# A change to a kernel

A Trainium2 kernel in raw Bass. Each change is traced through the code before it is run; then its result is given, and at the end why.

## The inputs

From the reference program:

~~~python
D_MODEL = 1024
BATCH = 1
SEQ = 256
DEPTH = 1
DEC_BATCH = 8
DEC_SEQ = 4
PAST_LEN = 2048
PAGE_SIZE = 128
LRU_WIDTH = D_MODEL
LRU_HEADS = 16
LRU_HEAD_DIM = LRU_WIDTH // LRU_HEADS
CONV_WIDTH = 4
LRU_C = 8.0
POOL_WIDTH = D_MODEL
POOL_WINDOWS = (2, 4, 8, 16)
POOL_GROUPS = len(POOL_WINDOWS)
POOL_GROUP_DIM = POOL_WIDTH // POOL_GROUPS
POOL_BUF = max(POOL_WINDOWS) - 1
N_EXPERTS = 32
TOP_K = 4
D_EXPERT = D_MODEL
SWIGLU_LIMIT = 7.0
SWIGLU_ALPHA = 1.702
PLE_DIM = 256
EPS = 1e-6
IN_COLS = LRU_WIDTH + POOL_WIDTH + 2 * D_MODEL
kernel_name = "hybrid_rglru_pool_moe_decode_step"
~~~

The reference program's inputs, by name, type and shape:

~~~text
x_prompt: float32 [1, 256, 1024]
x_sample: float32 [8, 4, 1024]
p_prompt: float32 [1, 1, 256, 256]
p_sample: float32 [1, 8, 4, 256]
state_lru_h: float32 [1, 8, 1024]
state_conv: float32 [1, 8, 3, 1024]
state_pool: float32 [1, 8, 15, 1024]
g_mix: float32 [1, 1024]
w_in: float32 [1, 1024, 4096]
conv_w: float32 [1, 4, 1024]
conv_b: float32 [1, 1024]
w_rg_a: float32 [1, 16, 64, 64]
b_rg_a: float32 [1, 1024]
w_rg_x: float32 [1, 16, 64, 64]
b_rg_x: float32 [1, 1024]
lru_lambda: float32 [1, 1024]
pool_w: float32 [1, 4, 256, 256]
pool_scale: float32 [1, 1024]
w_proj_a: float32 [1, 1024, 1024]
w_proj_b: float32 [1, 1024, 1024]
w_out: float32 [1, 1024, 1024]
g_moe: float32 [1, 1024]
w_router: float32 [1, 1024, 32]
b_router: float32 [1, 32]
w_gate_up: float32 [1, 32, 1024, 2048]
b_gate_up: float32 [1, 32, 2048]
w_down: float32 [1, 32, 1024, 1024]
b_down: float32 [1, 32, 1024]
g_ple: float32 [1, 1024]
w_ple_gate: float32 [1, 1024, 1024]
w_ple: float32 [1, 256, 1024]
g_ple_post: float32 [1, 1024]
g_final: float32 [1024]
~~~

## The kernel

This version passes the check below. Parts that the changes do not touch are left out, as marked.

~~~python
from contextlib import ExitStack
import concourse.bass as bass
from concourse import mybir
ALU = mybir.AluOpType
ACT = mybir.ActivationFunctionType
AX = mybir.AxisListType
F32 = mybir.dt.float32
BF16 = mybir.dt.bfloat16
I32 = mybir.dt.int32
U32 = mybir.dt.uint32
P = 128
D = 1024
KC = D // P
SEQ = 256
DB, DS = 8, 4
NTOK = SEQ + DB * DS
TT = 3
ROWS = [128, 128, 32]
TAIL = 48
CONV = 4
PB = 15
PG = 4
WIN = [2, 4, 8, 16]
HIST = DB * (PB + 1 + CONV - 1)
PLE = 256
EPS = 1e-6
NE = 32
TOPK = 4
CAP = 64
PASSES = -(-NTOK // CAP)
NCH = NE * PASSES
LIMIT, ALPHA = 7.0, 1.702
XA_W = (CONV - 1) + SEQ + DB * (CONV - 1 + DS)
# ... lines 34 to 40 stand in the diff
CHUNK_BANK = {"gate": 0, "hT": 0, "xT": 1, "up": 1, "x": 2, "out": 2}
B_S, B_Y = 3, [4, 5, 6]
PAIRS = NE // 2
GATE_LOADS, SMALL_LOADS = 4, 3
GU_PIECES, PIECES = KC // 2, KC // 2 + 2
BIAS_PARTS = 3
BIAS_ROWS = BIAS_PARTS * NE
V_GMIX, V_CW, V_CB, V_BRA, V_BRX, V_LAM, V_PS, V_GMOE, V_GPLE = 0, 8, 40, 48, 56, 64, 72, 80, 88
NVEC = 96
def front_pieces():
    uses, turn = [0] * SLOTS, {}
    for w, j, s in FRONT:
        turn[(w, j)] = (s, uses[s])
        uses[s] += 1
    return turn
# ... lines 56 to 63 stand in the diff
    def take(name, bank=None):
        if bank is None:
            bank = ring[at[0] % 4]
            at[0] += 1
        turns[name] = (bank, uses[bank])
        uses[bank] += 1
    for c in range(KC - 1):
        take(("uT", c), [0, 1, 2, 7, 3, 4, 5][c])
    take("vec0", 6)
    take("rstd", 6)
    take(("uT", KC - 1), 0)
    take("vec1", 6)
    at[0] = 1
# ... lines 77 to 91 stand in the diff
                take(("state", i, h))
        if w == "a":
            for t in range(TT):
                take(("pT", t))
        for c in range(KC):
            take((w, c))
    for t in range(TT):
        for half in range(2):
            take(("out", half, t))
        for h in range(2):
            if t:
                take(("xT", t - 1, h))
    take("logits")
    for h in range(2):
        take(("xT", TT - 1, h))
    take(("ple", 0, 0), 3)
    take(("ple", 0, 1), 4)
    take("rank")
    for i, name in enumerate([("ple", 2, 0), ("ple", 2, 1), ("ple", 1, 0), ("ple", 1, 1)]):
        take(name, 5 + i if i < 2 else 3 + i - 2)
    return turns, uses
def plan_tail():
    names = []
    for kind in ("x2T", "pg"):
        names += [(kind, t, h) for t in range(TT) for h in range(2)]
    return {name: (n % 8, n // 8) for n, name in enumerate(names)}
def chunk_turn(kind, n):
    turn = {"gate": 0, "hT": 1, "xT": 0, "up": 1, "x": -1, "out": 2}[kind]
    return CHUNK_BANK[kind], (max(0, 2 * n + turn) if isinstance(n, int) else n * 2 + turn)
# ... lines 121 to 124 left out
def hybrid_layer(nc, x_prompt, x_sample, p_prompt, p_sample, state_lru_h, state_conv, state_pool,
# ... lines 126 to 132 left out
    with ctx:
        def sb(name, shape, dt=F32):
            return ctx.enter_context(nc.sbuf_tensor(name, shape, dt))
        def sem(name):
            return ctx.enter_context(nc.semaphore(name))
        ps = ctx.enter_context(nc.psum_tensor("ps", [P, 8, 512], F32))
        ring = sb("ring", [P, SLOTS, KC, 512])
        x_tok = sb("x_tok", [P, TT, D])
        u_tok = sb("u_tok", [P, TT, D])
        work = sb("work", [P, 5, KC * NTOK])
        uT, ya, yb, ga, gb = (work[:, i, :].rearrange("p (c t) -> p c t", c=KC) for i in range(5))
        ident = sb("ident", [P, P])
        before = sb("before", [P, P], BF16)
# ... lines 146 to 148 left out
        gate_a = sb("gate_a", [P, KC, P])
# ... lines 150 to 158 left out
        hist_pool, hist_h, hist_conv = (hist[:, :, a:b] for a, b in
                                        ((0, DB * PB), (DB * PB, P), (P, HIST)))
        tail_a = sb("tail_a", [P, KC, TAIL])
        tail_b = sb("tail_b", [P, KC, TAIL])
        xa = sb("xa", [P, 2, 2 * XA_W])
        mixed = sb("mixed", [P, 2, NTOK])
        inv_count = sb("inv_count", [P, PB])
        stat = sb("stat", [P, 5, 4, TT])
        root_spare = sb("root_spare", [P, TT])
        sig_spare = sb("sig_spare", [P, TT])
        logits = sb("logits", [P, TT, NE])
# ... lines 170 to 173 left out
        chosen = sb("chosen", [P, TT, NE])
        member = sb("member", [P, TT, NE], BF16)
        comb = sb("comb", [P, TT, NE])
# ... lines 177 to 181 left out
        flat_u = u_tok[:].rearrange("p t d -> p (t d)")
        flat_x = x_tok[:].rearrange("p t d -> p (t d)")
        xc, r_, i_, a_ = (flat_u[:, k * 2 * XC_W:(k + 1) * 2 * XC_W].rearrange("p (c w) -> p c w", c=2)
                          for k in range(4))
        xb, s1, s2 = (flat_x[:, k * 2 * XB_W:(k + 1) * 2 * XB_W].rearrange("p (c w) -> p c w", c=2)
                      for k in range(3))
        raw_hist = work[:, 3, 0:D]
        raw_conv = work[:, 3, D:2 * D]
        raw_vec = work[:, 4, 0:P]
# ... lines 191 to 199 stand in the diff
        ple = flat_w[:, 5 * KC * NTOK - TT * D:5 * KC * NTOK].rearrange("p (t d) -> p t d", t=TT)
        g_post = gate_x[:].rearrange("p c w -> p (c w)")
# ... lines 202 to 209 stand in the diff
        up = flat_w[:, 1024:1536]
        sg = flat_w[:, 1536:2048]
        sel = flat_w[:, 2048:2048 + TT * CAP].rearrange("p (t s) -> p t s", s=CAP)
        hT = gate_a[:].rearrange("p c w -> p (c w)")[:, 0:KC * CAP].rearrange("p (c s) -> p c s", s=CAP)
        x_rows = gate_a[:].rearrange("p c w -> p (c w)")[:, 512:1024]
        used = poolw[:].rearrange("p a b c -> p (a b c)")
        o_pair = used[:, 0:D]
        sel_w = used[:, D:D + TT * P].rearrange("p (t s) -> p t s", t=TT)
        sel_wT = used[:, D + TT * P:D + 2 * TT * P].rearrange("p (t s) -> p t s", t=TT)
        old_hist = hist[:].rearrange("p c w -> p (c w)")
        onehot = old_hist[:, 0:TT * TOPK * NE].rearrange("p (t k e) -> p t k e", t=TT, k=TOPK)
        weighted = old_hist[:, 384:384 + TT * TOPK * NE].rearrange("p (t k e) -> p t k e", t=TT, k=TOPK)
# ... lines 222 to 227 left out
        landed = [sem(f"ring_landed{s}") for s in range(SLOTS)]
# ... lines 229 to 233 left out
        vec_landed = [sem(f"vec_landed{i}") for i in range(2)]
        hist_landed = sem("hist_landed")
        gates_landed = sem("gates_landed")
        small_landed = sem("small_landed")
# ... lines 238 to 245 stand in the diff
        decay_gated = sem("decay_gated")
        square_ready = sem("square_ready")
        mult_ready = sem("mult_ready")
        h_scanned = sem("h_scanned")
        ya_ready = sem("ya_ready")
        mixed_ready = sem("mixed_ready")
        merged_ready = sem("merged_ready")
        x_back = sem("x_back")
        state_stored = sem("state_stored")
# ... lines 255 to 263 left out
        bias_cast = sem("bias_cast")
        bias_rest = sem("bias_rest")
        bias_landed = sem("bias_landed")
# ... lines 267 to 284 left out
        roots = [sem(f"roots{g}") for g in range(5)]
        lam_set = sem("lam_set")
        stat_set = sem("stat_set")
# ... lines 288 to 290 left out
        def tok(t):
            return slice(t * P, t * P + ROWS[t])
# ... lines 293 to 295 left out
        def quarter(q):
            rows = ring[:, MOE_SLOT[q // 2], :, :].rearrange("p a b -> p (a b)").rearrange("p (k c) -> p k c", k=4)
# ... lines 298 to 300 left out
        def column_half(name):
            t, half = (name[2], name[1]) if name[0] == "out" else (name[1], name[2])
            at = ROWS[t] * half if t == TT - 1 else 0
            return slice(at, at + ROWS[t])
        def wait_filled(eng, name):
            bank, turn = turns[name]
            eng.wait_ge(filled[bank], turn + 1)
            return bank
# ... lines 309 to 332 left out
        class Chain:
# ... lines 334 to 341 left out
            def link(self, ins):
                self.need(self(ins))
        FRONT_IN = {"in": w_in[0], "a": w_proj_a[0], "b": w_proj_b[0], "out": w_out[0]}
# ... lines 345 to 347 left out
        def load_vectors(eng, part):
            for at, v in shares[part]:
                rows = v.rearrange("a (c p) -> (a c) p", p=P) if v is not conv_w \
                    else v.rearrange("a k (c p) -> (a k c) p", p=P)
                eng.dma_start(raw_vec[at:at + rows.shape[0], :], rows).then_inc(vec_landed[part], 16)
        block = ctx.enter_context(nc.Block())
        @block.sync
        def _(sp):
            def piece(dst_slot, src):
                return sp.dma_start(ring[:, dst_slot, :, :], src.rearrange("(k p) c -> p k c", p=P))
            def front_piece_used(w, j):
                bank, turn = turns[last_product(w, j)]
                sp.wait_ge(filled[bank], turn + 1)
            for t in range(2):
                sp.dma_start(x_tok[:, t, :], x_prompt[0, P * t:P * t + P, :]).then_inc(x_landed[t], 16)
            sp.dma_start(x_tok[0:32, 2, :], x_sample.rearrange("b t d -> (b t) d")).then_inc(x_landed[2], 16)
            def half_piece(k0):
                rows = FRONT_IN["in"][P * k0:P * k0 + 4 * P, 0:512].rearrange("(k p) c -> p k c", p=P)
                return sp.dma_start(ring[:, FRONT[0][2], k0:k0 + 4, :], rows)
# ... lines 367 to 379 stand in the diff
                    sp.dma_start(brouter[:], b_router[0:1, :].partition_broadcast(P)).then_inc(small_landed, 16)
                if s in holder:
                    front_piece_used(*holder[s])
                piece(s, FRONT_IN[w][:, 512 * j:512 * j + 512]).then_inc(landed[s], 16)
# ... lines 384 to 386 left out
            def piece_used(q, n):
                if q == GU_PIECES - 1 or q == PIECES - 1:
                    chunk_filled(sp, "up" if q < GU_PIECES else "out", n - 1)
                else:
                    sp.wait_ge(piece_used_up[q], n)
            def expert_piece(q, e):
                if q < GU_PIECES:
                    src = gu_rows[bass.ds(e * D + 2 * P * q, 2 * P), :].rearrange("(p k) c -> p (k c)", k=2)
                else:
                    src = dn_rows[bass.ds(e * D + 4 * P * (q - GU_PIECES), 4 * P), :] \
                        .rearrange("(p k) c -> p (k c)", k=4)
                sp.dma_start(whole_piece(q), src).then_inc(piece_landed[q], 16)
# ... lines 399 to 401 left out
            with sp.Fori(1, NE) as e:
# ... lines 403 to 405 left out
            sp.wait_ge(passes_ready, 1)
            passes = sp.value_load(passes_i[0:1, 0:1], min_val=1, max_val=PASSES)
            with sp.If(passes > 1):
                with sp.Fori(1, passes) as c:
                    with sp.Fori(0, NE) as e:
                        for q in range(PIECES):
                            piece_used(q, c * NE + e)
                            expert_piece(q, e)
            for q in range(4):
                piece_used(q // 2, passes * NE)
                sp.dma_start(quarter(q), w_ple_gate[0][256 * q:256 * q + 256, :]
                             .rearrange("(k p) c -> p k c", p=P)).then_inc(t_landed, 16)
            for t in range(TT):
                sp.wait_ge(y_ready, t + 1)
                dst = y_prompt[0, P * t:P * t + P, :] if t < 2 else y_sample.rearrange("b t d -> (b t) d")
                sp.dma_start(dst, y_tok[0:ROWS[t], t, :]).then_inc(y_stored, 16)
            sp.wait_ge(y_stored, 16 * TT)
        @block.gpsimd
        def _(pool):
            nc.gpsimd.memset(ident[:], 0.0).then_inc(pool_step, 1)
            nc.gpsimd.memset(before[:], 1.0).then_inc(pool_step, 1)
            pool.wait_ge(pool_step, 2)
            nc.gpsimd.affine_select(out=ident[:], in_=ident[:], compare_op=ALU.not_equal, fill=1.0, base=0,
                                    pattern=[[-1, P]], channel_multiplier=1).then_inc(consts_set, 1)
            nc.gpsimd.affine_select(out=before[:], in_=before[:], compare_op=ALU.is_gt, fill=0.0, base=0,
                                    pattern=[[1, P]], channel_multiplier=-1).then_inc(consts_set, 1)
            nc.gpsimd.memset(ones[:], 1.0).then_inc(consts_set, 1)
            nc.gpsimd.iota(iota_cap[:], pattern=[[1, CAP]], base=0, channel_multiplier=0,
                           allow_small_or_imprecise_dtypes=True).then_inc(consts_set, 1)
# ... lines 435 to 446 stand in the diff
            pool.dma_start(x_tok[0:32, 2, :], x_sample.rearrange("b t d -> (b t) d")).then_inc(x_back, 16)
            wait_filled(pool, ("gate", 3, 3))
            wait_filled(pool, ("pool", 3, 1))
            for t in range(2):
                pool.dma_start(p_tok[:, t, :], p_prompt[0, 0, P * t:P * t + P, :]).then_inc(p_landed, 16)
            pool.dma_start(p_tok[0:32, 2, :], p_sample[0].rearrange("b t d -> (b t) d")).then_inc(p_landed, 16)
            pool.dma_start(wple, w_ple[0].rearrange("(k p) c -> p k c", p=P)).then_inc(p_landed, 16)
# ... lines 454 to 459 stand in the diff
            stores = [
                (conv_prompt[0, 0], state_z[13:16, 0, :]),
                (pool_prompt[0, 0], state_z[1:16, 1, :]),
                (h_prompt[0], state_h[15:16, :]),
            ]
            for b in range(DB):
                at = 16 + DS * b
                stores += [(conv_sample[0, b], state_z[at + 1:at + DS, 0, :]),
                           (pool_sample[0, b, PB - DS:PB, :], state_z[at:at + DS, 1, :]),
                           (h_sample[0, b:b + 1, :], state_h[at + DS - 1:at + DS, :])]
# ... lines 470 to 479 stand in the diff
                .then_inc(g_last_landed, 16)
            pool.wait_ge(g_last_landed, 16)
            pool.wait_ge(g_post_landed, 16)
            pool.wait_ge(gain_landed, 16)
            pool.wait_ge(p_landed, 16 * 4)
        @block.tensor
        def _(pe):
# ... lines 487 to 491 left out
            def turn_block(bank, col, src, rows, width=P):
                return pe.transpose(ps[0:width, bank, col:col + rows], src, ident[0:rows, 0:rows])
            def product(name, pairs, out, ready=None):
                b = begin(name)
                for k, (lhs, rhs) in enumerate(pairs):
                    if ready is not None:
# ... lines 498 to 500 left out
            def wait_piece(w, j):
                s, turn = piece_turn[(w, j)]
                pe.wait_ge(landed[s], 16 * (turn + 1))
                return s
            def channel_block(name, s, c, rhs):
                col = (c % 4) * P
                if name == ("z", z_order()[0]):
                    b = begin(name)
                    for k in range(KC):
                        if k % 4 == 0:
                            pe.wait_ge(first_landed, 16) if k == 0 else pe.wait_ge(landed[s], 16)
# ... lines 512 to 518 left out
            def column_products(kind, t, rows, weights):
                names = [("out", h, t) if kind == "out" else (kind, t, h) for h in range(2)]
                if t < TT - 1:
                    for name, w in zip(names, weights):
                        product(name, list(zip(rows, w)), lambda b: ps[0:ROWS[t], b, :],
# ... lines 524 to 526 left out
                for k, row in enumerate(rows):
                    for name, w, b in zip(names, weights, banks):
                        mm = pe.matmul(ps[column_half(name), b, :], row, w[k], start=(k == 0),
                                       stop=(k == len(rows) - 1))
                        if k == len(rows) - 1:
                            mm.then_inc(filled[b], 1)
            pe.wait_ge(consts_set, 5)
# ... lines 534 to 538 left out
            for t in range(TT):
                pe.wait_ge(x_landed[t], 16)
                for c in range(KC - 1):
                    turn_input(c, t)
                if t == 1:
# ... lines 544 to 555 stand in the diff
                turn_input(KC - 1, t)
            def turn_histories():
                pe.wait_ge(hist_landed, 16 * 3)
                for i in range(3):
# ... lines 560 to 564 left out
            seen = {0}
            for n, c in enumerate(z_order()):
                s, _ = piece_turn[("in", c // 4)]
                if c // 4 not in seen:
# ... lines 569 to 581 stand in the diff
                    for i in range(2):
                        for q in range(2):
# ... lines 584 to 591 stand in the diff
                    for e in range(2):
                        product(("pool", g, e),
                                [(poolw[:, g, k, e * P:e * P + P], mixed[:, k, :]) for k in range(2)],
                                lambda b: ps[:, b, 0:NTOK])
            pe.wait_ge(ya_ready, PG)
# ... lines 597 to 603 left out
            turn_state(1, tail_b)
            wait_read(pe, ("pool", PG - 1, 0))
            wait_read(pe, ("pool", PG - 1, 1))
# ... lines 607 to 710 left out
            def weigh_down(n):
                b = CHUNK_BANK["out"]
                for j in range(2):
                    q = GU_PIECES + j
                    pe.wait_ge(piece_landed[q], n * 16 + 16)
                    for i in range(4):
                        at = D * i
# ... lines 718 to 730 left out
            pe.wait_ge(bias_cast, BIAS_PARTS)
# ... lines 732 to 773 left out
            for bank in B_Y:
                pe.wait_ge(emptied[bank], passes * NE + bank_uses[bank])
# ... lines 776 to 803 left out
        def _(act):
            step = Chain(act, act_step)
            load_vectors(act, 0)
            def square_sums(g, t, src, scratch):
                nc.scalar.activation(scratch[0:ROWS[t], :], src, ACT.Square,
                                     accum_out=stat[0:ROWS[t], g, 0, t:t + 1]).then_inc(squares[g], 1)
# ... lines 810 to 815 left out
            nc.scalar.activation(stat[:, 0, 2, :], stat[:, 0, 1, :], ACT.Sqrt).then_inc(roots[0], 1)
            b = wait_filled(act, "rstd")
            nc.scalar.copy(rstd_row, ps[:, b, 0:NTOK]).then_inc(emptied[b], 1)
# ... lines 819 to 831 left out
            def z_pool(p, i):
                c = 2 * p + i
                act.wait_ge(mixed_ready, p) if p else act.wait_ge(pads_set, 1)
                z_block(("z", 8 + c), xb[:, i, :], PB, hist_pool[:, c, :], tail_b[:, c, :])
            def lru_gates(p):
                if p:
                    act.wait_ge(h_scanned, p)
                for kind, dst, bias in ((0, r_, V_BRA), (1, i_, V_BRX)):
                    for i in range(2):
                        c = 2 * p + i
                        for q in range(2):
                            b = wait_filled(act, ("gate", p, 2 * i + q))
                            own = slice(64 * q, 64 * q + 64)
                            src = own if kind == 0 else slice(64 - 64 * q, 128 - 64 * q)
                            ins = nc.scalar.activation(dst[own, i, :], ps[src, b, 0:XC_W], ACT.Sigmoid,
                                                       bias=vec[own, bias + c:bias + c + 1])
# ... lines 848 to 861 left out
            def lru_mult(p):
                act.wait_ge(square_ready, p + 1)
                nc.scalar.activation(r_.rearrange("p c w -> p (c w)"), xa[:, p % 2, 0:2 * XC_W], ACT.Sqrt) \
                    .then_inc(mult_ready, 1)
            def lru_out(p):
                act.wait_ge(h_scanned, p + 1)
                for i in range(2):
                    nc.scalar.copy(ya[:, 2 * p + i, 0:SEQ], xc[:, i, 0:SEQ])
                    last = nc.scalar.copy(ya[:, 2 * p + i, SEQ:NTOK].rearrange("p (b t) -> p b t", b=DB),
                                          xc[:, i, SEQ:XC_W].rearrange("p (b w) -> p b w", b=DB)[:, :, CONV - 1:])
                last.then_inc(ya_ready, 1)
# ... lines 873 to 878 left out
            def z_gate(c):
                b = wait_filled(act, ("z", c))
                dst = ga[:, c - 16, :] if c < 24 else gb[:, c - 24, :]
                nc.scalar.activation(dst, ps[:, b, 0:NTOK], ACT.Sigmoid).then_inc(emptied[b], 1)
            for i in range(3):
                wait_read(act, ("hist", i))
            for p in range(4):
                z_lru(p, 0)
                if p:
                    lru_mult(p - 1)
                z_lru(p, 1)
                if p:
                    pool_out(p - 1)
# ... lines 892 to 904 stand in the diff
                    b = wait_filled(act, ("state", i, h))
                    dst = state_h[0:TAIL, 512 * h:512 * h + 512] if i == 2 else \
                        state_z[0:TAIL, i, 512 * h:512 * h + 512]
                    nc.scalar.copy(dst, ps[0:TAIL, b, :]).then_inc(emptied[b], 1)
            for t in range(TT):
                b = wait_filled(act, ("pT", t))
# ... lines 911 to 917 stand in the diff
                    act.wait_ge(bias_rest, i)
                nc.scalar.copy(bias_parts[0:rows, :], bias[0:rows, :]).then_inc(bias_cast, 1)
            for t in range(TT):
                for half in range(2):
                    wait_read(act, ("out", half, t))
                square_sums(1, t, x_tok[0:ROWS[t], t, :], u_tok[:, t, :])
                act.wait_ge(means[1], t + 1)
                nc.scalar.activation(stat[0:ROWS[t], 1, 2, t:t + 1], stat[0:ROWS[t], 1, 1, t:t + 1], ACT.Sqrt) \
                    .then_inc(roots[1], 1)
            for t in range(TT):
                act.wait_ge(top_ready, t + 1)
                nc.scalar.activation(wts[0:ROWS[t], t, 0:TOPK], top[0:ROWS[t], t, 0:TOPK], ACT.Exp,
                                     bias=wts[0:ROWS[t], t, 6:7],
# ... lines 931 to 949 left out
            nc.scalar.activation(stat[:, 2, 2, :], stat[:, 2, 1, :], ACT.Sqrt).then_inc(roots[2], 1)
# ... lines 951 to 955 left out
            with act.Fori(0, passes) as c:
                with act.Fori(0, PAIRS) as e2:
                    m = c * PAIRS + e2
                    for i in range(2):
                        n = m * 2 + i
                        chunk_read(act, "gate", n)
                        nc.scalar.activation(sg, gate, ACT.Sigmoid, scale=ALPHA).then_inc(sig_ready, 1)
# ... lines 963 to 968 left out
                        rows = o_pair[CAP * i:CAP * i + CAP, :]
                        nc.scalar.copy(rows[:, 0:512], ps[0:CAP, b, :])
                        nc.scalar.copy(rows[:, 512:1024], ps[CAP:2 * CAP, b, :]).then_inc(emptied[b], 1)
            for t in range(TT):
                for i in range(2 * TT):
                    if i // 2 == t:
                        bank, turn = pair_bank(i)
                        act.wait_ge(emptied[bank], passes * NE + (bank_uses[bank] + turn - 1))
# ... lines 977 to 980 left out
            nc.scalar.activation(stat[:, 3, 2, :], stat[:, 3, 1, :], ACT.Sqrt).then_inc(roots[3], 1)
            act.wait_ge(x2_squared, 1)
            for t in range(TT):
                R = ROWS[t]
                if t:
                    act.wait_ge(x3_ready, t)
                for half in range(2):
                    b = wait_tail_filled(act, ("pg", t, half))
                    nc.scalar.activation(sig[0:R, half, :], ps[column_half(("pg", t, half)), b, :], ACT.Sigmoid,
                                         scale=stat[0:R, 3, 3, t:t + 1]).then_inc(t_emptied[b], 1)
                nc.scalar.activation(root_spare[0:R, t:t + 1], stat[0:R, 3, 3, t:t + 1], ACT.Sqrt)
                act.wait_ge(x3_ready, t + 1)
                square_sums(4, t, x2[0:R, t, :], square_tail)
                act.wait_ge(means[4], t + 1)
                nc.scalar.activation(stat[0:R, 4, 2, t:t + 1], stat[0:R, 4, 1, t:t + 1], ACT.Sqrt) \
                    .then_inc(roots[4], 1)
                if t < TT - 1:
                    nc.scalar.activation(sig_spare[0:R, t:t + 1], stat[0:R, 3, 3, t:t + 1], ACT.Sigmoid)
        @block.vector
        def _(dve):
# ... lines 1001 to 1007 stand in the diff
                V.memset(inv_count[:, k:k + 1], 1.0 / (k + 1))
            step.link(V.memset(xa[:].rearrange("p b (c w) -> p (b c) w", c=2)[:, :, 0:CONV - 1], 0.0))
            def mean(g, rows, cols):
                V.tensor_scalar(stat[0:rows, g, 1, cols], stat[0:rows, g, 0, cols], 1.0 / D, EPS,
                                ALU.mult, ALU.add).then_inc(means[g], 1)
            dve.wait_ge(x_landed[1], 16)
            step.link(V.tensor_tensor(u_tok[:, 1, :], x_tok[:, 1, :], x_tok[:, 1, :], ALU.mult))
# ... lines 1015 to 1029 stand in the diff
                b = wait_filled(dve, ("uT", c))
                V.scalar_tensor_tensor(out=uT[:, c, :], in0=ps[:, b, 0:NTOK], scalar=vec[:, V_GMIX + c:V_GMIX + c + 1],
                                       in1=rstd_row, op0=ALU.mult, op1=ALU.mult).then_inc(emptied[b], 1)
            V.memset(xb[:, :, 0:PB], 0.0).then_inc(pads_set, 1)
# ... lines 1034 to 1036 left out
            for i in range(BIAS_PARTS):
                rows = slice(NE * i, NE * i + NE)
                V.tensor_copy(expert_col[rows, 0:NE], ident[rows, rows])
                V.tensor_copy(expert_col[rows, NE:NE + 1], ident[rows, NE * i:NE * i + 1])
# ... lines 1041 to 1047 left out
            step.link(V.tensor_scalar(L[0], lm, -1.0, None, ALU.mult))
            V.tensor_tensor(L[1], lm, L[0], ALU.max).then_inc(lam_abs, 1)
            step.link(V.tensor_scalar(L[3], L[0], 0.0, None, ALU.max))
            dve.wait_ge(lam_exp, 1)
            step.link(V.tensor_scalar(L[4], L[2], 2.0, None, ALU.add))
            step.link(V.reciprocal(L[5], L[4]))
            step.link(V.tensor_tensor(L[8], L[2], L[5], ALU.mult))
            step.link(V.tensor_tensor(L[9], L[8], L[8], ALU.mult))
            step.link(V.tensor_scalar(L[10], L[9], 1.0 / 17, None, ALU.mult))
            for m in range(15, 1, -2):
                step.link(V.scalar_tensor_tensor(out=L[10], in0=L[10], scalar=1.0 / m, in1=L[9], op0=ALU.add,
                                                 op1=ALU.mult))
            step.link(V.scalar_tensor_tensor(out=L[11], in0=L[10], scalar=1.0, in1=L[8], op0=ALU.add, op1=ALU.mult))
            step.link(V.scalar_tensor_tensor(out=L[11], in0=L[11], scalar=2.0, in1=L[3], op0=ALU.mult, op1=ALU.add))
            V.tensor_scalar(L[6], L[11], -8.0, None, ALU.mult)
            V.tensor_scalar(L[7], L[11], 8.0, None, ALU.mult).then_inc(lam_set, 1)
            def conv(p):
                for i in range(2):
                    wait_read(dve, ("z", 2 * p + i))
                if p:
                    dve.wait_ge(ya_ready, p)
                before_ = [0, 0]
                for k in range(CONV):
                    for i in range(2):
# ... lines 1072 to 1077 left out
                        else:
                            step.need(before_[i])
                            ins = V.scalar_tensor_tensor(out=xc[:, i, :], in0=src, scalar=w, in1=xc[:, i, :],
# ... lines 1081 to 1085 left out
            def pooling(g):
# ... lines 1087 to 1108 left out
                last.then_inc(mixed_ready, 1)
            def lru(p):
                dve.wait_ge(decay_ready, p + 1)
                sq = xa[:, p % 2, 0:2 * XC_W]
                flat = [t.rearrange("p c w -> p (c w)") for t in (a_, r_, i_, xc)]
                step.link(V.tensor_tensor(sq, flat[0], flat[0], ALU.mult))
                V.scalar_tensor_tensor(out=sq, in0=sq, scalar=1.0, in1=flat[1], op0=ALU.add, op1=ALU.mult) \
                    .then_inc(square_ready, 1)
                for i in range(4):
                    wait_read(dve, ("gate", p, i))
                step(V.tensor_tensor(flat[2], flat[2], flat[3], ALU.mult))
                step(V.memset(a_[:, :, SEQ:].rearrange("p c (b w) -> p c b w", b=DB)[:, :, :, CONV - 2:CONV - 1], 0.0))
                dve.wait_ge(mult_ready, p + 1)
                step(V.memset(xa[:, p % 2, :].rearrange("p (c w) -> p c w", c=2)[:, :, 0:CONV - 1], 0.0))
                step.link(V.memset(r_[:, :, 0:1], 1.0))
                step.link(V.tensor_tensor(flat[2], flat[2], flat[1], ALU.mult))
                step.link(V.tensor_copy(i_[:, :, SEQ:].rearrange("p c (b w) -> p c b w", b=DB)[:, :, :, CONV - 2],
                                        hist_h[:, 2 * p:2 * p + 2, :]))
                for i in range(2):
                    last = V.tensor_tensor_scan(out=xc[:, i, :], data0=a_[:, i, :], data1=i_[:, i, :], initial=0.0,
                                                op0=ALU.mult, op1=ALU.add)
# ... lines 1130 to 1134 left out
            dve.wait_ge(mixed_ready, PG)
            V.memset(x_tok[:, TT - 1, :], 0.0).then_inc(x_cleared, 1)
            for c in range(KC):
                b = wait_filled(dve, ("b", c))
                wait_read(dve, ("z", 24 + c))
                V.tensor_tensor(gb[:, c, :], gb[:, c, :], ps[:, b, 0:NTOK], ALU.mult).then_inc(emptied[b], 1)
            for c in range(KC):
                b = wait_filled(dve, ("a", c))
                wait_read(dve, ("z", 16 + c))
# ... lines 1144 to 1154 stand in the diff
                                       vec[:, at:at + 4].unsqueeze(2).to_broadcast([P, 4, ROWS[t]]), ALU.mult)
            def inverse_root(g, t):
                R = ROWS[t]
                dve.wait_ge(squares[g], t + 1)
                mean(g, R, slice(t, t + 1))
                dve.wait_ge(roots[g], t + 1)
                return V.reciprocal(stat[0:R, g, 3, t:t + 1], stat[0:R, g, 2, t:t + 1])
# ... lines 1162 to 1167 left out
            def channels_of(t):
                for h in range(2):
                    b = wait_filled(dve, ("xT", t, h))
                    turned(uT[:, 4 * h:4 * h + 4, tok(t)], b, t, V_GMOE + 4 * h).then_inc(emptied[b], 1)
            add_out(0)
            add_out(1)
            dve.wait_ge(state_stored, 16 * (4 + 3 * DB))
# ... lines 1175 to 1183 left out
            for t in range(TT):
                R = ROWS[t]
# ... lines 1186 to 1246 left out
            def gathered(n):
                b = chunk_filled(dve, "xT", n)
                V.tensor_tensor(in_halves(xg), by_channel(b), in_halves(xg_gain), ALU.mult).then_inc(emptied[b], 1)
# ... lines 1250 to 1254 left out
            dve.wait_ge(roots[2], 1)
            step.link(V.reciprocal(stat[:, 2, 3, :], stat[:, 2, 2, :]))
            for t in range(TT):
                R = ROWS[t]
# ... lines 1259 to 1265 left out
            with dve.Fori(0, passes) as c:
                with dve.Fori(0, PAIRS) as e2:
                    m = c * PAIRS + e2
                    for i in range(2):
# ... lines 1270 to 1283 left out
                        V.tensor_scalar(gate, ps[:, b, :], LIMIT, None, ALU.min).then_inc(emptied[b], 1)
                        dve.wait_ge(sig_ready, n + 1)
                        V.tensor_tensor(gate, gate, sg, ALU.mult).then_inc(swish_ready, 1)
# ... lines 1287 to 1296 left out
                    for i in range(2 * TT):
                        bank, turn = pair_bank(i)
                        dve.wait_ge(filled[bank], m * 2 + (bank_uses[bank] + turn + 1))
                        t, at = i // 2, 512 * (i % 2)
# ... lines 1301 to 1303 left out
            for t in range(TT):
                for h in range(2):
                    b = wait_tail_filled(dve, ("x2T", t, h))
                    turned(x2T[:, 4 * h:4 * h + 4, tok(t)], b, t, V_GPLE + 4 * h).then_inc(t_emptied[b], 1)
            dve.wait_ge(squares[3], TT)
            mean(3, P, slice(0, TT))
            dve.wait_ge(roots[3], 1)
            V.reciprocal(stat[:, 3, 3, :], stat[:, 3, 2, :]).then_inc(x2_squared, 1)
            dve.wait_ge(g_last_landed, 16)
            for t in range(TT):
                R = ROWS[t]
                for h in range(2):
# ... lines 1316 to 1319 left out
                    ins = V.tensor_tensor(x_half, x_half, s, ALU.add)
# ... lines 1321 to 1324 left out
                V.scalar_tensor_tensor(out=y_tok[0:R, t, :], in0=x2[0:R, t, :], scalar=stat[0:R, 4, 3, t:t + 1],
                                       in1=g_last[0:R, :], op0=ALU.mult, op1=ALU.mult).then_inc(y_ready, 1)
# ... lines 1327 to 1348 left out
~~~

## The check

Each version is built for the chip and then run in the instruction-level simulator with its race detector on. The run must end, and the outputs must be finite and agree with the reference within bounds. A version can fail by a data race, a semaphore race, a deadlock, NaN or inf, wrong values, a read of memory that it has not written, or a refusal by the build. The simulator fills memory that was never written with NaN and refuses most reads of bytes that still belong to an earlier tile.

## Change 1, to the kernel above

~~~diff
--- before.py
+++ after.py
@@ -34,7 +34,7 @@
 XC_W = XA_W - (CONV - 1)
 XB_W = PB + SEQ + DB * (PB + DS)
 SLOTS = 6
-FRONT = [("in", 0, 0), ("in", 2, 1), ("in", 1, 2), ("in", 3, 3), ("in", 4, 4), ("in", 5, 5),
+FRONT = [("in", 0, 0), ("in", 2, 1), ("in", 4, 2), ("in", 1, 3), ("in", 3, 4), ("in", 5, 5),
          ("in", 6, 0), ("in", 7, 1), ("b", 0, 2), ("b", 1, 3), ("a", 0, 4), ("a", 1, 5),
          ("out", 0, 0), ("out", 1, 1)]
 MOE_SLOT = [2, 3, 4, 5, 0, 1]
@@ -56,8 +56,12 @@
 def z_order():
     out = []
     for p in range(4):
-        out += [2 * p, 2 * p + 1, 8 + 2 * p, 9 + 2 * p]
-    return out + list(range(16, 32))
+        out += [2 * p, 2 * p + 1, 8 + 2 * p, 9 + 2 * p, 16 + 2 * p, 17 + 2 * p]
+    return out + list(range(24, 32))
+def gates_behind(n):
+    return n // 6 if n % 6 == 5 and n < 24 else None
+def pool_behind(n):
+    return n // 6 - 1 if n % 6 == 1 and 6 < n < 30 else None
 def plan_psum():
     turns, uses = {}, [0] * 8
     ring, at = [0, 1, 2, 7], [0]
@@ -77,15 +81,15 @@
     order = z_order()
     for n, c in enumerate(order):
         take(("z", c))
-        if n == 0:
+        if n == 1:
             for i in range(3):
                 take(("hist", i), 4 + i)
-        if n % 4 == 3 and n < 16:
+        if gates_behind(n) is not None:
             for i in range(4):
-                take(("gate", n // 4, i), 3 + i)
-        if n % 4 == 1 and 4 < n < 20:
+                take(("gate", gates_behind(n), i), 3 + i)
+        if pool_behind(n) is not None:
             for e in range(2):
-                take(("pool", n // 4 - 1, e))
+                take(("pool", pool_behind(n), e))
     for w, states in (("b", [0, 1]), ("a", [2])):
         for i in states:
             for h in range(2):
@@ -191,9 +195,9 @@
         flat_w = work[:].rearrange("p a b -> p (a b)")
         state_z = flat_w[:, 0:2 * D].rearrange("p (i d) -> p i d", i=2)
         at = KC * NTOK
-        bias = flat_w[:, at:at + 3 * D]
+        bias = flat_u[:, 0:3 * D]
         at += 3 * D
-        state_h = flat_w[:, at:at + D]
+        state_h = xa[:].rearrange("p a b -> p (a b)")[:, 0:D]
         bias_parts = flat_w[:, at:at + 3 * D // 2].bitcast(BF16)
         at += 3 * D // 2
         g_last = flat_w[:, at:at + D]
@@ -202,8 +206,7 @@
         p_tok = gate_a[:].rearrange("p c w -> p (c w)")[:, 0:TT * PLE].rearrange("p (t c) -> p t c", t=TT)
         wple = poolw[:].rearrange("p a b c -> p (a b c)").rearrange("p (k c) -> p k c", k=2)
         pT = mixed
-        rstd_row, rstd_diag = mixed[:, 0, :], mixed[:, 1, :]
-        ones_f = tail_b[:].rearrange("p c w -> p (c w)")[:, 0:P]
+        rstd_row = mixed[:, 0, :]
         square_row = xa[:].rearrange("p a b -> p (a b)")[:, 0:D]
         xg = flat_w[:, 0:KC * CAP].rearrange("p (c s) -> p c s", c=KC)
         gate = flat_w[:, 512:1024]
@@ -238,8 +241,7 @@
         consts_set = sem("consts_set")
         lam_abs = sem("lam_abs")
         lam_exp = sem("lam_exp")
-        ones_set = sem("ones_set")
-        diag_ready = sem("diag_ready")
+        rstd_ready = sem("rstd_ready")
         first_landed = sem("first_half_landed")
         xc_ready = sem("xc_ready")
         decay_ready = sem("decay_ready")
@@ -367,13 +369,14 @@
             half_piece(0).then_inc(first_landed, 16)
             half_piece(4).then_inc(landed[FRONT[0][2]], 16)
             holder = {FRONT[0][2]: FRONT[0][:2]}
-            for kind, w in enumerate((w_rg_a, w_rg_x)):
-                heads = w[0].rearrange("(c q) i j -> q i c j", q=2)
-                for q in range(2):
-                    at = 64 * (q ^ kind)
-                    sp.dma_start(gate_a[64 * q:64 * q + 64, :, at:at + 64], heads[q]).then_inc(gates_landed, 16)
             for w, j, s in FRONT[1:]:
                 if (w, j) == ("in", 1):
+                    for kind, wg in enumerate((w_rg_a, w_rg_x)):
+                        heads = wg[0].rearrange("(c q) i j -> q i c j", q=2)
+                        for q in range(2):
+                            at = 64 * (q ^ kind)
+                            sp.dma_start(gate_a[64 * q:64 * q + 64, :, at:at + 64], heads[q]) \
+                                .then_inc(gates_landed, 16)
                     sp.wait_ge(hist_landed, 16 * 3)
                     sp.dma_start(poolw[:], pool_w[0].rearrange("g (k p) c -> p g k c", p=P)).then_inc(small_landed, 16)
                     sp.dma_start(wrouter[:], w_router[0].rearrange("(k p) e -> p k e", p=P)).then_inc(small_landed, 16)
@@ -435,12 +438,13 @@
             nc.gpsimd.iota(iota_pass[:], pattern=[[CAP, PASSES]], base=0, channel_multiplier=0,
                            allow_small_or_imprecise_dtypes=True).then_inc(consts_set, 1)
             load_vectors(pool, 1)
+            pool.wait_ge(landed[FRONT[0][2]], 16)
             for dst, src in ((raw_hist[0:DB * PB, :], state_pool[0].rearrange("b t d -> (b t) d")),
                              (raw_hist[DB * PB:P, :], state_lru_h[0]),
                              (raw_conv[0:DB * (CONV - 1), :], state_conv[0].rearrange("b t d -> (b t) d"))):
                 pool.dma_start(dst, src).then_inc(hist_landed, 16)
+            pool.wait_ge(mixed_ready, PG)
             pool.dma_start(pool_sample[0, :, 0:PB - DS, :], state_pool[0, :, DS:PB, :]).then_inc(state_stored, 16)
-            pool.wait_ge(mixed_ready, PG)
             pool.wait_ge(x_cleared, 1)
             for t in range(2):
                 pool.dma_start(x_tok[:, t, :], x_prompt[0, P * t:P * t + P, :]).then_inc(x_back, 16)
@@ -454,6 +458,10 @@
             pool.dma_start(gain_pairs[:].rearrange("p (j k) -> p j k", k=2),
                            g_moe[0].rearrange("(j p k) -> p j k", p=P, k=2)).then_inc(gain_landed, 16)
             pool.dma_start(g_post, g_ple_post[0:1, :].partition_broadcast(P)).then_inc(g_post_landed, 16)
+            pool.wait_ge(ya_ready, PG)
+            for i in range(BIAS_PARTS):
+                pool.dma_start(bias[NE * i:NE * i + NE, 0:2 * D], b_gate_up[0]).then_inc(bias_landed, 16)
+                pool.dma_start(bias[NE * i:NE * i + NE, 2 * D:3 * D], b_down[0]).then_inc(bias_landed, 16)
             for i in range(3):
                 for h in range(2):
                     wait_read(pool, ("state", i, h))
@@ -470,10 +478,6 @@
             for dst, src in stores:
                 pool.dma_start(dst, src).then_inc(state_stored, 16)
             pool.wait_ge(state_stored, 16 * (len(stores) + 1))
-            wait_filled(pool, ("a", KC - 1))
-            for i in range(BIAS_PARTS):
-                pool.dma_start(bias[NE * i:NE * i + NE, 0:2 * D], b_gate_up[0]).then_inc(bias_landed, 16)
-                pool.dma_start(bias[NE * i:NE * i + NE, 2 * D:3 * D], b_down[0]).then_inc(bias_landed, 16)
             for half in range(2):
                 wait_filled(pool, ("out", half, TT - 1))
             pool.dma_start(g_last, g_final.rearrange("(a d) -> a d", a=1).partition_broadcast(P)) \
@@ -544,12 +548,11 @@
                     pe.wait_ge(vec_landed[0], 16 * len(shares[0]))
                     b = begin("vec0")
                     turn_block(b, 0, raw_vec[0:V_LAM, :], V_LAM).then_inc(filled[b], 1)
-            pe.wait_ge(ones_set, 1)
-            pe.wait_ge(diag_ready, TT)
+            pe.wait_ge(rstd_ready, 1)
             b = begin("rstd")
             for t in range(TT):
-                mm = pe.matmul(ps[:, b, t * P:t * P + ROWS[t]], ones_f[0:ROWS[t], :],
-                               rstd_diag[0:ROWS[t], tok(t)], start=True, stop=True)
+                mm = pe.matmul(ps[:, b, t * P:t * P + ROWS[t]], stat[0:ROWS[t], 0, 3, t:t + 1].to_broadcast([ROWS[t], P]),
+                               ident[0:ROWS[t], 0:ROWS[t]], start=True, stop=True)
             mm.then_inc(filled[b], 1)
             begin(("uT", KC - 1))
             for t in range(TT):
@@ -569,13 +572,13 @@
                     wait_piece("in", c // 4)
                     seen.add(c // 4)
                 channel_block(("z", c), s, c, uT)
-                if n == 0:
+                if n == 1:
                     pe.wait_ge(vec_landed[1], 16 * len(shares[1]))
                     b = begin("vec1")
                     turn_block(b, 0, raw_vec[0:NVEC, :], NVEC).then_inc(filled[b], 1)
                     turn_histories()
-                if n % 4 == 3 and n < 16:
-                    p = n // 4
+                p, g = gates_behind(n), pool_behind(n)
+                if p is not None:
                     if p == 0:
                         pe.wait_ge(gates_landed, 16 * GATE_LOADS)
                     pe.wait_ge(xc_ready, p + 1)
@@ -584,8 +587,7 @@
                             own = slice(64 * q, 64 * q + 64)
                             product(("gate", p, 2 * i + q), [(gate_a[own, 2 * p + i, :], xc[own, i, :])],
                                     lambda b: ps[:, b, 0:XC_W])
-                if n % 4 == 1 and 4 < n < 20:
-                    g = n // 4 - 1
+                if g is not None:
                     if g == 0:
                         pe.wait_ge(small_landed, 16 * SMALL_LOADS)
                     pe.wait_ge(mixed_ready, g + 1)
@@ -892,13 +894,15 @@
                     lru_out(p - 1)
                 z_pool(p, 0)
                 z_pool(p, 1)
+                z_gate(16 + 2 * p)
+                z_gate(17 + 2 * p)
                 lru_gates(p)
-            z_gate(16)
+            z_gate(24)
             lru_mult(3)
-            z_gate(17)
+            z_gate(25)
             pool_out(3)
             lru_out(3)
-            for c in range(18, 32):
+            for c in range(26, 32):
                 z_gate(c)
             for i in range(3):
                 for h in range(2):
@@ -911,7 +915,7 @@
                 nc.scalar.copy(pT[:, :, tok(t)], ps[:, b, 0:2 * P].rearrange("p (k t) -> p k t", k=2)[:, :, 0:ROWS[t]]) \
                     .then_inc(emptied[b], 1)
             act.wait_ge(bias_landed, 16 * 2 * BIAS_PARTS)
-            act.wait_ge(state_stored, 16 * (4 + 3 * DB))
+            wait_filled(act, ("b", KC - 1))
             for i in range(BIAS_PARTS):
                 rows = BIAS_ROWS - NE * i
                 if i:
@@ -1001,7 +1005,6 @@
             step = Chain(dve, dve_step)
             V = nc.vector
             V.memset(stat[:], 1.0).then_inc(stat_set, 1)
-            V.memset(ones_f, 1.0).then_inc(ones_set, 1)
             V.memset(topf[:], -1.0)
             V.memset(wts[:], 1.0)
             for k in range(PB):
@@ -1015,15 +1018,11 @@
             step.link(V.tensor_reduce(stat[:, 0, 0, 1:2], u_tok[:, 1, :], AX.X, ALU.add))
             dve.wait_ge(squares[0], TT - 1)
             mean(0, P, slice(0, TT))
-            dve.wait_ge(roots[0], 1)
-            step.link(V.reciprocal(stat[:, 0, 3, :], stat[:, 0, 2, :]))
-            dve.wait_ge(consts_set, 5)
-            for t in range(TT):
-                R = ROWS[t]
-                V.tensor_scalar(rstd_diag[0:R, tok(t)], ident[0:R, 0:R], stat[0:R, 0, 3, t:t + 1], None,
-                                ALU.mult).then_inc(diag_ready, 1)
             b = wait_filled(dve, "vec0")
             V.tensor_copy(vec[:, 0:V_LAM], ps[:, b, 0:V_LAM]).then_inc(emptied[b], 1)
+            dve.wait_ge(roots[0], 1)
+            V.reciprocal(stat[:, 0, 3, :], stat[:, 0, 2, :]).then_inc(rstd_ready, 1)
+            dve.wait_ge(consts_set, 5)
             wait_read(dve, "vec0")
             wait_read(dve, "rstd")
             for c in range(KC):
@@ -1144,11 +1143,12 @@
                 V.tensor_tensor(ga[:, c, :], ga[:, c, :], ps[:, b, 0:NTOK], ALU.mult).then_inc(emptied[b], 1)
                 wait_read(dve, ("a", c))
                 V.tensor_tensor(ga[:, c, :], ga[:, c, :], gb[:, c, :], ALU.add).then_inc(merged_ready, 1)
-            for i in range(1, BIAS_PARTS):
-                rows = BIAS_ROWS - NE * i
-                dve.wait_ge(bias_cast, i)
-                V.tensor_tensor(bias[0:rows, :], bias[0:rows, :], bias_parts[0:rows, :], ALU.subtract) \
-                    .then_inc(bias_rest, 1)
+                if c in (1, 3):
+                    i = (c + 1) // 2
+                    rows = BIAS_ROWS - NE * i
+                    dve.wait_ge(bias_cast, i)
+                    V.tensor_tensor(bias[0:rows, :], bias[0:rows, :], bias_parts[0:rows, :], ALU.subtract) \
+                        .then_inc(bias_rest, 1)
             dve.wait_ge(x_back, 16 * TT)
             def turned(dst, bank, t, at):
                 return V.tensor_tensor(dst, ps[:, bank, :].rearrange("p (c t) -> p c t", c=4)[:, :, 0:ROWS[t]],
~~~

### Trace

1. Hunks in order.
- `FRONT`: `in4` moves to slot 2, `in1` to 3, `in3` to 4.
- `z_order`, `gates_behind`, `pool_behind`: gate columns 16..23 come forward; gate and pool products move; the `plan_psum` turns follow.
- `bias` moves to `flat_u[:, 0:3D]`, `state_h` to `xa`; `bias_parts` stays.
- `rstd_diag`, `ones_f`, `ones_set`, `diag_ready` go; `rstd_ready` comes.
- SP: the gate-weight loads are issued just before `in1`.
- Pool: histories wait for `landed[0]`; the `pool_sample` copy comes after `mixed_ready`; bias loads come after `ya_ready`.
- PE: broadcast `stat` is the stationary operand; `vec1` and histories come after n=1; gate and pool conditions change.
- ACT: two `z_gate` calls per pass; the `state_stored` wait becomes `("b", KC-1)` filled.
- DVE: startup order; the bias subtractions sit inside the `a` loop at c=1 and c=3.

2. Ring slots. Order is now 0,1,8,9,16,17, 2,3,10,11,18,19, 4,5,12,13,20,21, 6,7,14,15,22,23, 24..31. Slot 0 `in0` ends at column 3 (n=7), slot 1 `in2` at 11 (n=9), slot 2 `in4` at 19 (n=11), slot 3 `in1` at 7 (n=19), slot 4 `in3` at 15 (n=21), slot 5 `in5` at 23 (n=23). Reloads wait through `front_piece_used`, and in every piece 4j+3 is still the last column. The body of `last_product` is left out. Final holders stay b in 2,3, a in 4,5, out in 0,1, so `MOE_SLOT` meets the same order.

3. Does SP deadlock with Pool? Pool waits `landed[0] >= 16`, supplied by `half_piece(4)`. SP issues that before reaching `sp.wait_ge(hist_landed, 16 * 3)`. The next increment of `landed[0]` comes from `in6`, which waits for n=7, and n=7 itself needs the first load. There is neither a cycle nor an ambiguous count. Gate loads are issued ahead of that SP wait, and PE waits `16 * GATE_LOADS` = 64 for four DMAs.

4. PSUM plan against PE order. z0 takes bank 1, z1 bank 2, then `vec1` is in 6, with histories in 4,5,6. Bank 6 is used as vec0, rstd, vec1, hist2, the same in both plan and PE. Gates come at n=5,11,17,23; pools at n=7,13,19,25 with g=0..3. The ring still takes 32 + 8 = 40 turns, a multiple of four, so everything after it has its old bank and count.

5. ACT drains in which order? First trip: 0,1,8,9,16,17, gates 0. Second: 2, mult 0, 3, pool 0, out 0, 10,11,18,19, gates 1. PE: 2,3,pool 0,10,11,18,19,gates 1. These agree. z18 reuses the bank of pool(0,0), which `pool_out(0)` empties earlier on ACT. z2 reuses z8's bank, z3 z9's, pool 0 those of z16 and z17; all are drained before. The middle trip p=2 has the same shape. Last: z24, z25, pool 3 on PE; `z_gate(24)`, `lru_mult(3)`, `z_gate(25)`, `pool_out(3)` on ACT. `conv(p)` needs `ya_ready` p, given by `lru_out(p-1)` ahead of the gates of p. No cycle appears. The DVE loop order itself is left out.

6. Early `ga` writes: do they hit raw histories? `raw_hist` and `raw_conv` occupy `work[:, 3, 0:2D]`, and `ga` is `work[:, 3]`. z16 now writes there on the first trip. ACT first executes `wait_read(act, ("hist", i))` for all three; each emptied count follows the PE transpose that read the raw rows. Closed. `raw_vec` lies in `gb`, whose first write is z24, far behind the `vec1` transpose on in-order PE.

7. The rstd operand. `stat[0:R,0,3,t:t+1].to_broadcast([R, P])` is SBUF fp32 with a free step of zero, and `ident` is fp32 as well. The product out[m,n] = sum over k of rstd[k]·ident[k,n] = rstd[n], for all 128 output rows. That matches the old ones-times-diagonal result. Rows are 128,128,32. The Trainium skill's page on TensorE gives no bar on a zero step; its column-step range for fast weight load contains zero and excludes fp32 anyway. Writer: the reciprocal with `.then_inc(rstd_ready, 1)`; reader: `pe.wait_ge(rstd_ready, 1)`. `ident` is covered by `pe.wait_ge(consts_set, 5)` at the start. No later DVE instruction nearby reads that column, so dropping the link exposes nothing.

8. Startup order on DVE: it waits for `vec0` before `roots[0]`. PE issues vec0 at t=1, before its rstd wait, and its rows come from the ACT queue. PE then needs bank 6 emptied, which the preceding `tensor_copy` does. No cycle. With `ones_f` gone, no printed line uses `ones_set` or `diag_ready`.

9. `bias` in `flat_u`. 3D = 3072 columns is exactly u_tok. The aliases xc, r_, i_, a_ take 4·624 = 2496. Last users: the DVE scan of p=3, then ACT's copies in `lru_out(3)`, which raise `ya_ready` to 4. Pool waits `ya_ready, PG` before the DMAs. PE's gate reads of xc precede the scan through the gate drains. Next writer of u_tok: `square_sums(1, ...)` on ACT, after the third cast on the same in-order queue. DVE's last subtraction precedes that cast by `act.wait_ge(bias_rest, i)`. Ordered on each side.

10. `bias_parts` is 5376..6912, inside yb (4608..6912). Old state_h stood there; it has moved away, so the `state_stored` wait has lost that purpose. The remaining reader is the b products' yb (their operand lines are left out); ACT waits for `("b", KC-1)`, and matmuls complete in order. ya, still read by the a products while bias is casting, ends at 4608 and is no longer overlaid.

11. `state_h` in xa: 2·630 = 1260 columns hold 1024. ACT writes it after `lru_out(3)`, hence after DVE's last xa memset and its own sqrt read. Rows 0..47 are written and the stores read up to row 47. Does dropping ACT's `state_stored` wait free state_z (0..2048) early? ACT's next writes there are `sg`, behind DVE's routing, which follows `dve.wait_ge(state_stored, 16 * (4 + 3 * DB))`. The count is 27 stores plus one = 28, equal to 4+24. Whether omitted lines alias xa later cannot be seen; DVE-dependent ones are behind that wait.

12. DVE pause inside the a loop. At c=1 it waits `bias_cast` 1. ACT needs state 2 and pT, both issued by PE before a0, then 96 of `bias_landed` from Pool, which depends on `x_cleared`, gate 3, pool 3 and `ya_ready`, never on an a product. Pool issues bias before waiting on state reads. At c=3 it waits cast 2, which needs `bias_rest` 1, given at c=1. Rows run 96, 64, 32 as before. The chain moves forward.

13. `pool_sample` merely moves on Pool's queue; its count still enters the final wait.

14. Weighing: no printed line opens a race, a cycle or a wrong value. The riskiest new access is the bias DMA over the LRU buffers, closed by `pool.wait_ge(ya_ready, PG)` before it and `bias_rest` behind it. Early `ga` writes are closed by the histories' `wait_read`. Residual doubt lies in omitted aliases of xa or u_tok and the broadcast stationary operand. The forecast is that the version passes.

Verdict before the run: it passes the check (chance of passing: 83 in 100).

### Result

The version failed with a data race.

~~~text
RaceCondition: Single-core race (core 0)
WRITE(u_tok) without proper synchronization with prior op READ(u_tok) which is Activation instruction #179, but this WRITE is only synchronized with Activation instructions through #178.
Prior Instruction I-1842 : ACT TensorCopy wait:S[bias_rest]>=2 out=[dt.bfloat16@work_set+10752:[[23040, 32], [1, 3072]]] in=[dt.float32@u_tok_set:[[3072, 32], [1, 3072]]]  update:S[bias_cast]++1
Current Instruction I-1845 : ACT Activation wait:S[psum_emptied7]>=18 out=[dt.float32@u_tok_set:[[3072, 128], [1, 1024]], dt.float32@stat_set+12:[[60, 128], [1, 1]]] in=[dt.float32@x_tok_set:[[3072, 128], [1, 1024]], 0, 1, 0] func=ActivationFunctionType.Square  update:S[squares1]++1
~~~

## Trying a fix

The prior instruction, I-1842, is ACT's third cast: after `bias_rest` reaches 2 it reads `u_tok` on 32 rows and 3072 columns, as instruction #179, and raises `bias_cast`. The current instruction, I-1845, is the `ACT.Square` of `square_sums(1, 0, ...)`, whose scratch output is `u_tok[:, 0, :]`. Its wait is on `psum_emptied7`; the synchronization reaches only #178. Step 9 took the shared ACT queue for order, but issue order does not complete the read. The line `bias = flat_u[:, 0:3 * D]` set this off by putting `bias` over that scratch. The repair must make ACT see its third cast complete before the first square. One wait for `BIAS_PARTS` after the cast loop covers all three scratch slices and keeps the new placement of `bias`.

~~~diff
--- before.py
+++ after.py
@@ -922,4 +922,5 @@
                     act.wait_ge(bias_rest, i)
                 nc.scalar.copy(bias_parts[0:rows, :], bias[0:rows, :]).then_inc(bias_cast, 1)
+            act.wait_ge(bias_cast, BIAS_PARTS)
             for t in range(TT):
                 for half in range(2):
~~~

Each of the three casts raises `bias_cast` once, so a count of 3 includes the read in I-1842, and all squares come after it. The casts are ahead of the wait and need `bias_rest` only up to 2, so no cycle arises. DVE's two subtractions are already covered by `bias_rest`. The remaining risk is a second race at left-out uses of `u_tok` or `xa`, hidden by this first report; it weighs moderately. Chance of passing: 85 in 100.

The patched version passed the check.

The pass confirms that ACT's wait for all three casts orders the squares' scratch writes behind them, and that no second race was hidden; the patched version was not run on a chip. The patch cures the fault and keeps the whole change. It gives up any overlap of the third cast's end with the first square. The wait could equally stand just before `square_sums(1, t, ...)` at t = 0.

## Why change 1 failed

The deciding rule comes from the checker's message: on ACT, a scratch write over bytes that an earlier compute instruction reads needs a wait or an explicit drain that covers that read, and the engine's program order is neither. In the old kernel `bias` lay in `flat_w`, so the square overwrote nothing that a cast read. Harm on a chip is unclear: ACT is strict FIFO, and this is a write after read.

The trace in hindsight. Step 9 went wrong. It found exactly this pair, "Next writer of u_tok: `square_sums(1, ...)` on ACT, after the third cast on the same in-order queue", and closed it by issue order. The Trainium skill's ScalarE page says that back-to-back ACTIVATEs overlap, and its VectorE page reports a ScalarE accumulator output read stale by the next op without a semaphore; neither lets queue order stand for completion.

The printed code showed the gap. `then_inc(bias_cast, 1)` fires three times, while the printed DVE waits, `dve.wait_ge(bias_cast, i)` under `if c in (1, 3)`, reach 2. The step's next sentence, on `bias_rest`, orders DVE's last subtraction before the cast, not the cast before the square. Its "Ordered on each side" was thus false, and step 14 repeated it by calling `bias_rest` the closing line. Step 14's "no printed line opens a race" was false for the same reason.

The counts in steps 9 to 11 recount correctly: 2496 columns, 5376..6912, 1260 columns, and 28 DMAs counted by `state_stored` (27 in `stores` plus the `pool_sample` copy).

To carry over. When a buffer is moved onto an engine's scratch area, find a wait, direct or through another engine, that covers the last reader's completion before the next writer, even when both run on the same engine. The final count of the last reader's own semaphore is the plainest one to look for. Here the printed wait for all three casts, `pe.wait_ge(bias_cast, BIAS_PARTS)`, is on PE and did not order the square.
